# A change to a kernel

A Trainium2 kernel in Tile. Each change is traced through the code before it is run; then its result is given, and at the end why.

## The inputs

From the reference program:

~~~python
D_MODEL = 1024
BATCH = 1
SEQ = 512
DEPTH = 1
GRID_W = 64
CTX_LEN = 256
HEAD_DIM = 64
N_HEADS = 16
N_KV_HEADS = 4
GROUP = N_HEADS // N_KV_HEADS
ATTN_W = N_HEADS * HEAD_DIM
KV_W = N_KV_HEADS * HEAD_DIM
WINDOW = 128
ATTN_BLOCK = 128
ATTN_SCALE = HEAD_DIM ** -0.5
ROPE_BASE = 10000.0
ROPE_PAIRS = HEAD_DIM // 4
POOL_WINDOWS = (2, 4, 8, 16)
N_POOL_GROUPS = len(POOL_WINDOWS)
POOL_W = D_MODEL
POOL_GROUP_W = POOL_W // N_POOL_GROUPS
IN_W = ATTN_W + 2 * KV_W + POOL_W + 2 * D_MODEL
SPLIT_POINTS = (ATTN_W, ATTN_W + KV_W, ATTN_W + 2 * KV_W,
                ATTN_W + 2 * KV_W + POOL_W, ATTN_W + 2 * KV_W + POOL_W + D_MODEL)
N_EXPERTS = 32
TOP_K = 4
D_FF = D_MODEL
SWIGLU_ALPHA = 1.702
SWIGLU_LIMIT = 7.0
EXPERT_BLOCK = 128
NORM_EPS = 1e-5
NEG_INF = -1e30
kernel_name = 'hybrid_dit_gqa_pool_moe_block'
_drawn_inputs = setup_inputs
def setup_inputs(seed: int = 0) -> dict:
    key = jax.random.key(seed)
    ks = jax.random.split(key, 24)
    def nrm(k, shape, scale):
        return jax.random.normal(k, shape, jnp.float32) * scale
    D = D_MODEL
    return {
        'x': nrm(ks[0], (BATCH, SEQ, D), 1.0),
        'c': nrm(ks[1], (BATCH, D), 1.0),
        'ctx': nrm(ks[2], (BATCH, CTX_LEN, D), 1.0),
        'c_ctx': nrm(ks[3], (D,), 1.0),
        'w_ada': nrm(ks[4], (DEPTH, D, 6 * D), 0.5 * D ** -0.5),
        'b_ada': nrm(ks[5], (DEPTH, 6 * D), 0.02),
        'norm1_g': 1.0 + nrm(ks[6], (DEPTH, D), 0.02),
        'norm2_g': 1.0 + nrm(ks[7], (DEPTH, D), 0.02),
        'w_in': nrm(ks[8], (DEPTH, D, IN_W), D ** -0.5),
        'b_in': nrm(ks[9], (DEPTH, IN_W), 0.02),
        'attn_sink': nrm(ks[10], (DEPTH, N_HEADS), 0.5),
        'w_pool': nrm(ks[11], (DEPTH, N_POOL_GROUPS, POOL_GROUP_W, POOL_GROUP_W), POOL_GROUP_W ** -0.5),
        'pool_scale': 1.0 + nrm(ks[12], (DEPTH, POOL_W), 0.02),
        'w_attn_br': nrm(ks[13], (DEPTH, ATTN_W, D), ATTN_W ** -0.5),
        'w_pool_br': nrm(ks[14], (DEPTH, POOL_W, D), POOL_W ** -0.5),
        'w_out': nrm(ks[15], (DEPTH, D, D), D ** -0.5),
        'w_router': nrm(ks[16], (DEPTH, D, N_EXPERTS), D ** -0.5),
        'b_router': nrm(ks[17], (DEPTH, N_EXPERTS), 0.01),
        'w_gu': nrm(ks[18], (DEPTH, N_EXPERTS, D, 2 * D_FF), D ** -0.5),
        'b_gu': nrm(ks[19], (DEPTH, N_EXPERTS, 2 * D_FF), 0.02),
        'w_down': nrm(ks[20], (DEPTH, N_EXPERTS, D_FF, D), D_FF ** -0.5),
        'b_down': nrm(ks[21], (DEPTH, N_EXPERTS, D), 0.02),
        'final_g': 1.0 + nrm(ks[22], (D,), 0.02),
    }
def setup_inputs(seed=0):
    import zlib
    import numpy as np
    out = dict(_drawn_inputs(seed))
    spreads = {}
    factors = {'ctx': 3.335,
     'norm1_g': 8.0,
     'norm2_g': 19.682,
     'b_in': 6.552,
     'attn_sink': 8.0,
     'pool_scale': 7.963,
     'b_router': 48.84,
     'b_gu': 42.091,
     'b_down': 64.0,
     'final_g': 8.326}
    for name, (base, spread) in spreads.items():
        noise = np.random.default_rng([zlib.crc32(name.encode()), seed]).standard_normal(out[name].shape)
        drawn = base * np.exp(spread * noise) if base else spread * noise
        out[name] = __import__('jax').numpy.asarray(drawn.astype(out[name].dtype))
    for name, factor in factors.items():
        out[name] = (out[name] * factor).astype(out[name].dtype)
    return out
~~~

## The kernel

This version passes the check below. Parts that the changes do not touch are left out, as marked.

~~~python
from functools import partial
from contextlib import ExitStack
import numpy as np
import concourse.bass as bass
import concourse.tile as tile
from concourse import mybir
from concourse._compat import with_exitstack
F32 = mybir.dt.float32
F32R = mybir.dt.float32r
BF = mybir.dt.bfloat16
I32 = mybir.dt.int32
U32 = mybir.dt.uint32
AF = mybir.ActivationFunctionType
ALU = mybir.AluOpType
AX = mybir.AxisListType
P = 128
D = 1024
L = 512
LC = 256
KT = D // P
NT = L // P
NTC = LC // P
HD = 64
NKV = 4
GRP = 4
SCALE = HD ** -0.5
EPS = 1e-5
NE = 32
TOPK = 4
CAP = 96
# ... lines 31 to 38 left out
OQ, OK, OV, OU, OGA, OGP = 0, 1024, 1280, 1536, 2560, 3584
# ... lines 40 to 60 left out
def body(ctx, tc, x, c, cx, c_ctx, w_ada, b_ada, norm1_g, norm2_g, w_in, b_in, attn_sink, w_pool,
# ... lines 62 to 70 left out
    w_gu, b_gu, w_down, b_down = w_gu[0], b_gu[0], w_down[0], b_down[0]
    out = out[0]
    cp = ctx.enter_context(tc.tile_pool(name="cp", bufs=1))
    sp = ctx.enter_context(tc.tile_pool(name="sp", bufs=1))
    wk = ctx.enter_context(tc.tile_pool(name="wk", bufs=1))
    ps = ctx.enter_context(tc.tile_pool(name="ps", bufs=1, space=bass.MemoryType.PSUM))
    dp = ctx.enter_context(tc.tile_pool(name="dp", bufs=1, space=bass.MemoryType.DRAM))
    def slot(i, shape, dt, name):
        return sp.tile(shape, dt, tag=f"s{i}", name=name)
    wac = {"i": 0}
    def wa(shape, dt, name, i=None):
# ... lines 82 to 84 left out
        return wk.tile(shape, dt, tag=f"wa{i}", bufs=1, name=name)
    def wb(shape, dt, name):
        return wk.tile(shape, dt, tag="wb", bufs=5, name=name)
    def small(shape, dt, name, bufs=4):
        return wk.tile(shape, dt, tag=f"sm_{name}", bufs=bufs, name=name)
    def ps_s(name):
        return ps.tile([P, 1024], F32, tag="S", bufs=2, name=name)
    def ps_b(tag, name):
        return ps.tile([P, 512], F32, tag=tag, bufs=2 if tag == "PT" else 1, name=name)
    rr = {"i": 0, "tags": ("PT", "PV", "PT", "PJ")}
    def ps_any(name):
        rr["i"] += 1
        return ps_b(rr["tags"][rr["i"] % len(rr["tags"])], name)
    def split(hi, lo, raw, eng="act"):
        if eng == "act":
            act.copy(hi, raw)
        elif eng == "pool":
            pool.tensor_copy(hi, raw)
        else:
            dve.tensor_copy(hi, raw)
        dve.tensor_sub(lo, raw, hi.bitcast(F32))
    def mm3(o, lh, ll, rh, rl, n, last=True, first=True):
        k = 0
        for i in range(n):
            for a, b in ((lh, rh), (ll, rh), (lh, rl)):
                pe.matmul(o, a(i), b(i), start=first and k == 0, stop=last and k == 3 * n - 1)
                k += 1
    jp = cp.tile([P, P], I32, name="jp")
    pool.iota(jp, pattern=[[1, P]], base=0, channel_multiplier=-1)
    ident = cp.tile([P, P], F32, name="ident")
    dve.tensor_scalar(ident, jp, 0.0, None, op0=ALU.is_equal)
    ss = cp.tile([P, 6], F32, name="ss")
# ... lines 117 to 131 stand in the diff
        return lambda k: hx[v][k // 4][:, k % 4, :]
    ring = {"r": 0}
    RD = (9, 10)
    def load_w(src, name):
        raw = slot(RD[ring["r"] % len(RD)], [P, KT, 256], F32, name)
        ring["r"] += 1
        nc.sync.dma_start(raw, src.rearrange("(k p) n -> p k n", p=P))
        return raw
    def hw(shape, dt, name):
        return wk.tile(shape, dt, tag="hw", bufs=4, name=name)
    def halves(raw, m, eng="act"):
        hi = hw([P, KT, P], F32R, "whi")
        lo = hw([P, KT, P], F32R, "wlo")
        split(hi, lo, raw[:, :, m * P:(m + 1) * P], eng)
# ... lines 146 to 154 left out
    ones1 = onesf[0:1, :]
# ... lines 156 to 160 left out
    bv = wk.tile([1, 256], F32, tag="tv", bufs=1, name="bv")
# ... lines 162 to 164 left out
    def roped(pt, off, m, nm, t=None, t2=None):
        if t is None:
            t, t2 = wb([P, L], F32, "rope_t"), wb([P, L], F32, "rope_s")
        act.activation(t, pt, AF.Identity, bias=bcol(off, m), scale=1.0)
# ... lines 169 to 183 left out
    def x_load(i):
        src = x if i < 2 else cx
        r0 = i * 256 if i < 2 else 0
        nc.sync.dma_start(xt[i], src[r0:r0 + 256].rearrange("(t p) n -> p t n", p=P))
    def wada_load(j):
        for part in (1, 0):
            i = (13, 14, 15, "wa", "wa")[(2 * j + 1 - part) % 5]
            raw = wa([P, KT, 256], F32, "wada") if i == "wa" else slot(i, [P, KT, 256], F32, "wada")
            c0 = part * D + j * 256
            nc.sync.dma_start(raw, w_ada[:, c0:c0 + 256].rearrange("(k p) n -> p k n", p=P))
            wad[j, part] = raw
    def norm1(i):
        for j in range(2):
            jk = hw([P, D], F32, "junk")
# ... lines 198 to 202 left out
    def gemv(j):
        raw = wad.pop((j, 1))
# ... lines 205 to 211 left out
        pr = [hw([P, 4, 256], F32, "gemp") for i in range(2)]
        for i in range(2):
            ks = slice(4 * i, 4 * i + 4)
# ... lines 215 to 222 left out
        for part in (1, 0) if j == 0 else (0,):
# ... lines 224 to 233 left out
        mrow, pt, k0 = adt.pop(j), hts[2 * j], 2 * j
# ... lines 235 to 241 left out
        for part in (1, 0):
# ... lines 243 to 251 left out
    def ht(k):
        pt = hts[k] = ps_s("hT")
# ... lines 254 to 256 left out
        pt = hts.pop(k)
# ... lines 258 to 266 left out
    def v_part(j):
        if j == 0:
            vps.extend(ps_b(t, "vps") for t in ("PT", "PT", "PV"))
        for t in range(NT + NTC):
# ... lines 271 to 273 left out
            for k in (2 * j, 2 * j + 1):
                hv = [hxa(v)(k)[:, t * P:(t + 1) * P] if t < NT else hc[v][:, k, (t - NT) * P:(t - NT + 1) * P]
# ... lines 276 to 343 left out
        pt = ps_s("kps")
# ... lines 345 to 367 left out
        pt = ps_b("PJ" if m else "PV", "qps")
# ... lines 369 to 378 left out
    def ada_load(q, s_):
        c0 = 2 * D + q * 256
        raw = slot(s_, [P, KT, 256], F32, "wada2")
# ... lines 382 to 394 left out
    def ada_out(q, raw):
        part, cc = divmod(q, 4)
        o = wb([1, 256], F32, "adab")
        nc.sync.dma_start(o, b_ada[0:1, 2 * D + q * 256:2 * D + (q + 1) * 256])
        pt = ps_b("PT", "adaps")
# ... lines 400 to 402 left out
    def att_scores(S, qs, g, n, h, lo_b, nl):
# ... lines 404 to 406 left out
        for a, b in ((0, min(2, nl)), (2, nl)):
# ... lines 408 to 410 left out
            ks = slice((lo_b + a) * P, (lo_b + b) * P)
# ... lines 412 to 417 left out
    def unit(u):
# ... lines 419 to 421 left out
        return dict(g=g, n=n, lo=lo_b, nl=nl, nk=NTC + nl, W=LC + nl * P,
                    prob=wa([P, GRP, 640], F32, "prob"), den=small([P, GRP], F32, "den"),
                    nm=small([P, GRP], F32, "nm"), es=small([P, GRP], F32, "es"))
# ... lines 425 to 439 left out
    def a_exp(U, h, S):
        hd, W, nmh = GRP * U["g"] + h, U["W"], U["nm"][:, h:h + 1]
        act.activation(U["prob"][:, h, 0:W], S[:, 0:W], AF.Exp, bias=nmh, scale=SCALE,
                       accum_out=U["den"][:, h:h + 1])
# ... lines 444 to 449 left out
        U["ph", j] = wk.tile([P, L], F32R, tag="ph", bufs=3, name="ph")
        act.copy(U["ph", j], U["tp", j])
    def b_lo(U, j):
        pl = wk.tile([P, L], F32R, tag="pl", bufs=3, name="pl")
# ... lines 454 to 459 left out
        vv, ph, pl = U.pop(("pq", j))
# ... lines 461 to 463 left out
        U["tv"] = wk.tile([64, L], F32, tag="tv", bufs=1, name="tv")
        act.copy(U["tv"], U["o"][64:128, :])
    def b_out2(U):
        U["ot"] = wk.tile([P, 2, P], F32, tag="ot", bufs=1, name="ot")
# ... lines 468 to 470 left out
            dve.tensor_add(U["ot"][par * 64:par * 64 + 64], o4[0:64, par], t4[:, par])
# ... lines 472 to 482 left out
    acol = cp.tile([P, 24], F32, name="acol")
# ... lines 484 to 494 left out
            def f():
                z = wb([P, L], F32, "gzt")
                act.activation(z, pt, AF.Identity, bias=bcol(off, m), scale=1.0)
                nc.sync.dma_start(gz[i], z)
# ... lines 499 to 543 left out
        pt = ps_b("PT", "adaps")
# ... lines 545 to 552 left out
        pt = ps_b("PT", "adaT2")
# ... lines 554 to 560 left out
    tiles, srcs = [], []
# ... lines 562 to 588 left out
        def f():
            pool.tensor_sub(lo[:, k], src, hi[:, k].bitcast(F32))
            if part == 1 and m == 1:
                s_load(r + 2)
            wdone[i] = wdone.get(i, 0) + 1
# ... lines 594 to 623 left out
    at = [None] * NKV
# ... lines 625 to 650 left out
        st = stream()
# ... lines 652 to 759 left out
        raw = load_w(w_in[:, OU + g * 256:OU + (g + 1) * 256], "wu_")
        wpr = wk.tile([P, 2, 256], F32, tag="pl", bufs=3, name="wpr")
        nc.sync.dma_start(wpr, w_pool[g].rearrange("(k p) n -> p k n", p=P))
        wph = wk.tile([P, 2, 256], F32R, tag="ph", bufs=3, name="wph")
        wpl = wk.tile([P, 2, 256], F32R, tag="pl", bufs=3, name="wpl")
# ... lines 765 to 794 left out
    g1b, s2b, t2b = rowb[0][:, 0], rowb[0][:, 1], rowb[1][:, 0]
    mg0 = [slot(("17a", "17b")[v], [P, 2, L], F32R, f"mg0{v}") for v in range(2)]
    mg = [slot(18 + i, [P, 2, 2, L], F32R, f"mg{i}") for i in range(2)]
    mgx = [[wk.tile([P, L], F32R, tag=("ph", "pl")[v], bufs=3, name="mgx") for m in range(2)]
           for v in range(2)]
    def mga(k, v):
        if k < 2:
            return mg0[v][:, k, :]
        return mg[k // 2 - 1][:, v, k % 2, :] if k < 6 else mgx[v][k - 6]
# ... lines 804 to 817 left out
    ws, wsh, wor = [None] * 4, [None] * 4, []
# ... lines 819 to 822 left out
        raw = slot(2 + i, [P, KT, 256], F32, "wo")
# ... lines 824 to 831 left out
    raw, braw, sgs = None, br_load(0), br_gate(0)
    adas = {NADA: ada_load(NADA, 2), NADA + 1: ada_load(NADA + 1, 3)}
    for dst, part in ((g1b, 2), (t2b, 3)):
# ... lines 835 to 845 left out
        pt = ps_any("brps")
# ... lines 847 to 871 left out
    if "po" in dbg:
        for g in range(4):
            nc.sync.dma_start(dbg["po"][g], po[g].bitcast(F32))
        for k in range(8):
            for v in range(2):
                nc.sync.dma_start(dbg["mg"][v, :, k, :], mga(k, v).bitcast(F32))
        for i in range(2):
            nc.sync.dma_start(dbg["rowb"][i], rowb[i])
        return
    h2d = dp.tile([L, D], F32, name="h2d")
    acc = dp.tile([L, D], F32, name="acc")
    for j in range(2):
        wo_split(3, j)
# ... lines 885 to 892 stand in the diff
    iota32 = cp.tile([P, NE], F32, name="iota32")
    pool.iota(iota32, pattern=[[1, NE]], base=0, channel_multiplier=0, allow_small_or_imprecise_dtypes=True)
    iota128 = cp.tile([P, P], F32, name="iota128")
    pool.iota(iota128, pattern=[[1, P]], base=1, channel_multiplier=0, allow_small_or_imprecise_dtypes=True)
    pcol = cp.tile([NE, 1], F32, name="pcol")
    pool.iota(pcol, pattern=[[0, 1]], base=0, channel_multiplier=1, allow_small_or_imprecise_dtypes=True)
    tokc = cp.tile([P, NT], F32, name="tokc")
    pool.iota(tokc, pattern=[[P, NT]], base=-int(BIG), channel_multiplier=1,
              allow_small_or_imprecise_dtypes=True)
    lstr = cp.tile([P, P], BF, name="lstr")
    dve.tensor_scalar(lstr, jp, 0.0, None, op0=ALU.is_gt)
    onesb = cp.tile([P, P], BF, name="onesb")
    pool.memset(onesb, 1.0)
    igs = cp.tile([P, NE], I32, name="igs")
    gts = cp.tile([P, NE], F32, name="gts")
    Mb = cp.tile([P, NT, NE], BF, name="Mb")
    G = cp.tile([P, NT, NE], F32, name="G")
    rank1 = cp.tile([P, NT, NE], F32, name="rank1")
    ss4 = cp.tile([P, NT, 4], F32, name="ss4")
    ss2 = cp.tile([P, NT], F32, name="ss2")
    rs2 = cp.tile([P, NT], F32, name="rs2")
    X1, H2, TK = [None] * NT, [None] * NT, [None] * NT
    ht = slot(16, [P, 2, KT, P], F32, "h2T")
    def w_load(t):
        xh = slot(13 + t % 3, [P, 2, D], F32, "xh")
        X1[t], H2[t] = xh[:, 0], xh[:, 1]
        nc.sync.dma_start(X1[t], x[t * P:(t + 1) * P])
# ... lines 920 to 996 stand in the diff
        tmp = wb([P, TOPK, NE], F32, "tabR")
        dve.tensor_mul(tmp, oh4, rank1[:, t, None, :].to_broadcast([P, TOPK, NE]))
# ... lines 999 to 1016 stand in the diff
            tab["ps"] = ps_b("PJ", "tabps")
        for j in range(TOPK):
            pe.matmul(tab["ps"][0:CAP, 0:3 * NE], tab["a", t][:, j, :],
                      tab["b", t][:, j].rearrange("p c e -> p (c e)"),
                      start=t == 0 and j == 0, stop=t == NT - 1 and j == TOPK - 1)
# ... lines 1022 to 1037 stand in the diff
        i = RS[mr["r"] % len(RS)]
        mr["r"] += 1
        raw = wa([P, 2, D], F32, "mw", 1) if i == "wa1" else slot(i, [P, 2, D], F32, "mw")
        nc.sync.dma_start(raw, src)
        return raw
    def hi_tile():
        mr["h"] += 1
        return slot(HS[(mr["h"] - 1) % len(HS)], [P, 2, D], F32R, "mwh")
    def lo_tile():
        mr["l"] += 1
        return slot(LS[(mr["l"] - 1) % len(LS)], [P, 2, D], F32R, "mwl")
    def msplit(raw):
# ... lines 1050 to 1057 stand in the diff
    g2r = hw([P, D], F32, "g2r")
    nc.sync.dma_start(g2r, bc_row(adad[3], D))
    ltok = cp.tile([P, 1], F32, name="ltok")
    def gather(ig):
        xg = xgb[mr["x"] % 2][0:CAP]
        mr["x"] += 1
        pool.indirect_dma_start(out=xg, out_offset=None, in_=h2d,
                                in_offset=bass.IndirectOffsetOnAxis(ap=ig, axis=0),
                                bounds_check=L - 1, oob_is_err=False)
        return xg
    def dyn_gather(dr, dc):
        oh = wk.tile([P, NT, CAP], F32R, tag="ph", bufs=3, name="oh")
        for t in range(NT):
            pool.tensor_scalar(oh[:, t, :], iota128[:, 0:CAP], dr[:, t:t + 1], None, op0=ALU.is_equal)
        sl = ps_b("PT", "slps")
# ... lines 1073 to 1076 left out
        gt = small([P, 1], F32, "gt")[0:CAP]
# ... lines 1078 to 1080 left out
        pt = ps_b("PT", "trps")
# ... lines 1082 to 1084 left out
    def prep_x(xg, i, xT):
        ks = slice(4 * i, 4 * i + 4)
        trans_split(xg[:, i * L:(i + 1) * L], xT[:, 0, ks, :], xT[:, 1, ks, :])
    def new_xT():
        return wa([P, 2, KT, CAP], F32R, "xT", 0)
    def mm_chunk(os_, lhs, w, first, last, by_half=False):
# ... lines 1091 to 1094 left out
        seen, left = set(), [x[3] for x in seq]
        for k, a, b, j in seq:
            left.remove(j)
            pe.matmul(os_[j], lhs(a, k), b[:, k, j * L:(j + 1) * L], start=first and j not in seen,
                      stop=last and j not in left)
            seen.add(j)
    def scatter(y, iscat):
# ... lines 1102 to 1130 stand in the diff
        if isinstance(e, int):
            return src[e, rows, c0:c0 + D].rearrange("(k p) n -> p k n", p=P)
# ... lines 1133 to 1152 stand in the diff
        if kind == "d":
            if first:
                st["dn"] = [ps_b(("PV", "PJ")[q], "dn")[0:CAP] for q in range(2)]
            mm_chunk(st["dn"], lambda a, k: st["aT"][kk // 2][:, a, kk % 2 * 2 + k, :], w, first, last,
                     last and st is ST[-1])
            return
        if first:
            st[kind] = ps_s("gu")[0:CAP, :]
        halves_ = [st[kind][:, j * L:(j + 1) * L] for j in range(2)]
        mm_chunk(halves_, lambda a, k: st["xT"][:, a, 2 * kk + k, :], w, first, False)
        if last:
            for j in range(2):
                st["bias"](halves_[j], (D if kind == "l" else 0) + j * L)
    def f_gm(st):
        gs = slot(13, [P, 2, D], F32, "gs")
# ... lines 1168 to 1185 left out
    def f_y(st, n):
        if n == 0:
            st["y"] = hw([P, D], F32, "y")[0:CAP]
        cs = slice(n * L, (n + 1) * L)
# ... lines 1190 to 1197 left out
    fin = {}
    def fin_load():
        s_ = [RS[i % len(RS)] for i in range(nch - len(RS), nch)]
        fin["free"] = s_[6:]
        fin["y"] = slot(s_[5], [P, 2, D], F32R, "yhl")
        gj = slot(s_[3], [P, 2, D], F32, "fgj")
        fin["g"], fin["j"] = gj[:, 0], gj[:, 1]
        nc.sync.dma_start(fin["g"], bc_row(final_g, D))
        fin["x"] = [wa([P, 2, D], F32, "fx", 1) if i == "wa1" else slot(i, [P, 2, D], F32, "fx")
                    for i in (s_[0], s_[1], s_[2], s_[4])]
    def fx_load():
        for t in range(NT):
            nc.sync.dma_start(fin["x"][t][:, 0], acc[t * P:(t + 1) * P])
    def fin_lo(st, n):
        cs = slice(n * L, (n + 1) * L)
        dve.tensor_sub(fin["y"][0:CAP, 1, cs], st["y"][:, cs], fin["y"][0:CAP, 0, cs].bitcast(F32))
    def fin_add(i, t):
        cs = slice(i * L, (i + 1) * L)
# ... lines 1216 to 1222 stand in the diff
            pool.tensor_mul(xt_[:, 1, cs], xt_[:, 0, cs], fin["g"][:, cs])
    def fin_out():
        xs, ssum = fin["x"], small([P, NT], F32, "fsum", 2)
        dve.reduce_sum(ssum, ss3, axis=AX.X)
        rsqrt(rs3, ssum, NT, "fin")
        for t in (0, 3, 1, 2):
            if t == 3:
                act.activation(xs[t][:, 1], xs[t][:, 1], AF.Copy, scale=rs3[:, t:t + 1])
            else:
                dve.scalar_tensor_tensor(xs[t][:, 1], xs[t][:, 0], rs3[:, t:t + 1], fin["g"], op0=ALU.mult,
                                         op1=ALU.mult)
            nc.sync.dma_start(out[t * P:(t + 1) * P], xs[t][:, 1])
    def fin_rest(first):
        for t in range(2):
            fin_add(0, t)
        if first:
            fin_lo(ST[-1], 1)
# ... lines 1240 to 1244 left out
    ss3 = cp.tile([P, NT, 2], F32, name="ss3")
    rs3 = cp.tile([P, NT], F32, name="rs3")
    def fin_oh():
        it = wk.tile([P, L], F32, tag="pl", bufs=3, name="iota512")
        pool.iota(it, pattern=[[1, L]], base=0, channel_multiplier=0, allow_small_or_imprecise_dtypes=True)
        fin["o"] = wk.tile([P, L], F32R, tag="pl", bufs=3, name="ohT")
# ... lines 1251 to 1257 stand in the diff
            st["xT"] = new_xT()
        prep_x(st["xg"], i, st["xT"])
    lst = cp.tile([P, 2, MAXB], F32, name="lst")
    lsti = cp.tile([1, MAXB + 1], I32, name="lsti")
    lt = {}
    def f_cm():
        lt["p"] = ps_b("PT", "cnt")
        for t in range(NT):
            pe.matmul(lt["p"][0:NE, 0:1], Mb[:, t, :], onesb[:, 0:1], start=t == 0, stop=t == NT - 1)
    def f_cv():
        lw = lt["lw"] = wk.tile([NE, P], F32, tag="ot", bufs=1, name="lw")
        cnt, nb, fl = lw[:, 0:1], lw[:, 1:2], lw[:, 3:3 + NBL]
        dve.tensor_copy(cnt, lt["p"][0:NE, 0:1])
        dve.tensor_scalar(fl, iota32[0:NE, 1:NBL + 1], float(CAP), None, op0=ALU.mult)
        dve.tensor_scalar(fl, fl, cnt, None, op0=ALU.is_lt)
        dve.reduce_sum(nb, fl, axis=AX.X)
# ... lines 1274 to 1279 left out
    def f_sv():
# ... lines 1281 to 1285 left out
        dve.tensor_scalar(d_, iota32[0:NE, 0:MAXB], stt, None, op0=ALU.subtract)
        dve.tensor_scalar(oh_, d_, nb, None, op0=ALU.is_lt)
        dve.scalar_tensor_tensor(oh_, d_, 0.0, oh_, op0=ALU.is_ge, op1=ALU.mult)
        dve.tensor_scalar(lw[:, 64:64 + MAXB], oh_, pcol, None, op0=ALU.mult)
        dve.tensor_scalar(d_, d_, 1.0, float(CAP), op0=ALU.add, op1=ALU.mult)
        dve.tensor_mul(lw[:, 64 + MAXB:64 + 2 * MAXB], d_, oh_)
    def f_lm():
        lt["p"] = ps_b("PT", "lst2")
        pe.matmul(lt["p"][:, 0:2 * MAXB], onesf[0:NE, :], lt["lw"][:, 64:64 + 2 * MAXB], start=True, stop=True)
    def f_lv():
        dve.tensor_copy(lst.rearrange("p a b -> p (a b)"), lt["p"][:, 0:2 * MAXB])
# ... lines 1297 to 1303 stand in the diff
        if e:
            chunks += [(e - 1, "d", kk) for kk in range(4)]
    chunks += [(NE - 1, "d", kk) for kk in range(4)]
    idx = {c: i for i, c in enumerate(chunks)}
    nch = len(chunks)
    raws, spl = {}, {}
    def do_load(c):
        if c < nch:
            raws[c] = mload(chunk_src(*chunks[c]))
    def do_hi(c):
        if c < nch:
            raw = raws.pop(c)
            hi = hi_tile()
            act.copy(hi, raw)
            spl[c] = (hi, raw)
    def do_lo(c, eng=dve):
        if c < nch:
            hi, raw = spl[c]
            lo = lo_tile()
            eng.tensor_sub(lo, raw, hi.bitcast(F32))
            spl[c] = (hi, lo)
    RGE = 12
    due = {}
    def at(c, fn, *a):
        due.setdefault(c, []).append((fn, a))
    for e in range(NE):
        st = ST[e]
        g, l, d = (idx[e, kind, 0] for kind in "gld")
        at(g + 4, f_gm, st), at(g + 4, f_sgm, st), at(g + 5, f_gs, st)
        at(l + 4, f_av, st)
        t0 = idx[e + 1, "g", 0] if e + 1 < NE else l + 4
        at(t0 + 1, f_aT, st, 0), at(t0 + 2, f_aT, st, 1)
        at(d + 4, f_y, st, 0), at(d + 4, f_y, st, 1)
# ... lines 1337 to 1349 stand in the diff
            at(g + 1, f_lm), at(g + 3, f_lv)
        if e == RGE:
            at(g + 1, f_regs)
    at(nch - 6, fin_oh), at(nch - 5, fin_load), at(nch - 2, fx_load)
    LS_ = len(HS) - 1
    with tc.manual_schedule():
        units = [(t, i) for t in range(2) for i in range(4)] + [(t, i) for i in range(2) for t in (2, 3)]
        units += [(t, i) for t in (2, 3) for i in (2, 3)]
        for t in range(3):
# ... lines 1359 to 1452 stand in the diff
            if c < nch:
                e, kind, kk = chunks[c]
                chunk_mm(ST[e], kind, kk, spl.pop(c))
            do_lo(c + LS_)
            do_load(c + LS_ + len(RS))
        fin_rest(True)
        HS, LS, RS = (0, 1), (14, 19), fin["free"]
        mr["r"] = 0
        with tc.For_i(0, lt["n"], 1) as it:
            e = nc.values_load(lsti[0:1, bass.ds(it, 1)], min_val=0, max_val=NE - 1)
            brow = slot(15, [1, 2 * D], F32, "brow")
            nc.sync.dma_start(brow, b_gu[bass.ds(e, 1), :])
            dr = wb([P, NT], F32, "dr")
            thr = wb([P, 1], F32, "thr")
# ... lines 1467 to 1478 left out
            xg, iscat, gt = dyn_gather(dr, dc)
            xT = new_xT()
# ... lines 1481 to 1501 left out
def kernel(**inputs):
# ... lines 1503 to 1508 left out
    for name, a in named:
        arrays[f"in_{name}_dram"] = a
        args.append(nc.dram_tensor(f"in_{name}_dram", a.shape, mybir.dt.from_np(a.dtype),
                                   kind="ExternalInput").ap())
    for i, (shape, dtype) in enumerate(_OUTS):
        dt = mybir.dt.from_np(np.dtype(dtype))
        args.append(nc.dram_tensor(f"out_{i}_dram", shape, dt, kind="ExternalOutput").ap())
# ... lines 1516 to 1519 left out
~~~

## The check

Each version is built for the chip and then run in the instruction-level simulator with its race detector on. The run must end, and the outputs must be finite and agree with the reference within bounds. A version can fail by a data race, a semaphore race, a deadlock, NaN or inf, wrong values, a read of memory that it has not written, or a refusal by the build. The simulator fills memory that was never written with NaN and refuses most reads of bytes that still belong to an earlier tile. Tile gives a tile its slot at its first write; tiles of one tag take their slots in the order in which the code first writes them, while other ready work may be reordered; a deadlock over slots is found when the kernel is built. The race detector takes semaphore waits and drains, with what follows from them, as order. Queue order serves between TensorE's matmuls and transposes, except in the row-tile case below; on another engine it does not order a compute instruction's write after an earlier compute instruction's read, whatever the distance. It also counts as data races, when nothing orders them, two engines on one PSUM bank and 32-partition quadrant, reads included; two matmuls from different row tiles of one tiling mode into one bank and quadrant; and two Pool instructions in which different Q7 cores both read or both write the same 16 partitions, the cores being counted from each operand's start partition. A wait on an engine's compute instruction covers its earlier compute instructions. Most reads of SBUF or PSUM bytes last written under another tensor's name are refused, padding included.

## Change 1, to the kernel above

~~~diff
--- before.py
+++ after.py
@@ -117,15 +117,19 @@
     rs = cp.tile([P, 6], F32, name="rs")
     half = cp.tile([P, 6], F32, name="half")
     pool.memset(half, -0.5)
-    def rsqrt(o, s, n, nm):
+    def rsqrt_a(o, s, n):
         v = small([P, 6], F32, "rv", 2)
-        t = small([P, 6], F32, "rt", 2)
         dve.tensor_scalar(v[:, :n], s, 1.0 / D, EPS, op0=ALU.mult, op1=ALU.add)
         pool.tensor_tensor(o, v[:, :n], half[:, :n], op=ALU.pow)
+        return v
+    def rsqrt_b(o, v, n):
+        t = small([P, 6], F32, "rt", 2)
         dve.tensor_mul(t[:, :n], o, o)
         dve.tensor_mul(t[:, :n], t[:, :n], v[:, :n])
         dve.tensor_scalar(t[:, :n], t[:, :n], -0.5, 1.5, op0=ALU.mult, op1=ALU.add)
         dve.tensor_mul(o, o, t[:, :n])
+    def rsqrt(o, s, n, nm):
+        rsqrt_b(o, rsqrt_a(o, s, n), n)
     hx = [[slot(2 * v + i, [P, 4, L], F32R, f"hx{v}{i}") for i in range(2)] for v in range(2)]
     hc = [slot(4 + v, [P, KT, LC], F32R, f"hc{v}") for v in range(2)]
     def hxa(v):
@@ -885,8 +889,14 @@
     n2row = hw([P, D], F32, "n2row")
     wr = hw([P, KT, NE], F32, "wr")
     nc.sync.dma_start(wr, w_router.rearrange("(k p) e -> p k e", p=P))
-    br = cp.tile([NE, 1], F32, name="br")
-    nc.sync.dma_start(br, b_router.rearrange("o e -> e o"))
+    br = cp.tile([1, NE], F32, name="br")
+    nc.sync.dma_start(br, b_router)
+    lcon = cp.tile([P, NE], F32, name="lcon")
+    pt = ps_any("lcps")
+    for k in range(KT):
+        pe.matmul(pt[:, 0:NE], acol[:, 8 + k:9 + k].to_broadcast([P, P]), wr[:, k, :], start=k == 0, stop=False)
+    pe.matmul(pt[:, 0:NE], ones1, br, start=False, stop=True)
+    act.copy(lcon, pt[:, 0:NE])
     dve.tensor_scalar(s2b, s2b, 1.0, None, op0=ALU.add)
     nc.sync.dma_start(n2row, bc_row(norm2_g[0], D))
     dve.tensor_mul(s2b, s2b, n2row)
@@ -920,77 +930,75 @@
     def n2_s(t, i):
         cs = slice(i * 256, (i + 1) * 256)
         dve.tensor_mul(H2[t][:, cs], X1[t][:, cs], s2b[:, cs])
-    def w_out_q(t, i, late=False):
-        ts, cs = slice(t * P, (t + 1) * P), slice(i * 256, (i + 1) * 256)
+    def w_out_mm(t, i):
+        ts = slice(t * P, (t + 1) * P)
+        pt = ps_any("ops")[:, 0:256]
+        mm3(pt, lambda k: mga(k, 0)[:, ts], lambda k: mga(k, 1)[:, ts],
+            lambda k: wsh[i][:, k, :], lambda k: ws[i][:, k, :], KT)
+        return pt
+    def w_out_v(t, i, pt):
+        cs = slice(i * 256, (i + 1) * 256)
         x1, h2 = X1[t], H2[t]
-        pt = ps_any("ops")
-        mm3(pt[:, 0:256], lambda k: mga(k, 0)[:, ts], lambda k: mga(k, 1)[:, ts],
-            lambda k: wsh[i][:, k, :], lambda k: ws[i][:, k, :], KT)
-        dve.tensor_mul(h2[:, cs], pt[:, 0:256], g1b[:, cs])
+        dve.tensor_mul(h2[:, cs], pt, g1b[:, cs])
         dve.tensor_add(x1[:, cs], x1[:, cs], h2[:, cs])
-        jk = wb([P, 256], F32, "jk")
+        jk = wk.tile([P, 256], F32, tag="tv", bufs=1, name="jk")
         act.activation(jk, x1[:, cs], AF.Square, accum_out=ss4[:, t, i:i + 1])
-        if not late:
-            n2_s(t, i)
-    def n2_r(t):
+        dve.tensor_mul(h2[:, cs], x1[:, cs], s2b[:, cs])
+    def n2_ra(t):
         dve.reduce_sum(ss2[:, t:t + 1], ss4[:, t, :], axis=AX.X)
-        rsqrt(rs2[:, t:t + 1], ss2[:, t:t + 1], 1, f"n2_{t}")
-    def n2_h(t):
-        h2 = H2[t]
-        for i in range(2):
-            cs = slice(i * L, (i + 1) * L)
-            dve.scalar_tensor_tensor(h2[:, cs], h2[:, cs], rs2[:, t:t + 1], t2b[:, cs], op0=ALU.mult,
-                                     op1=ALU.add)
+        TK[t] = rsqrt_a(rs2[:, t:t + 1], ss2[:, t:t + 1], 1)
+    def n2_rb(t):
+        rsqrt_b(rs2[:, t:t + 1], TK[t], 1)
+    def n2_h(t, i):
+        h2, cs = H2[t], slice(i * L, (i + 1) * L)
+        dve.scalar_tensor_tensor(h2[:, cs], h2[:, cs], rs2[:, t:t + 1], t2b[:, cs], op0=ALU.mult,
+                                 op1=ALU.add)
     def h2_out(t):
-        nc.sync.dma_start(h2d[t * P:(t + 1) * P], H2[t])
+        pool.dma_start(h2d[t * P:(t + 1) * P], H2[t])
     def acc_out(t):
-        nc.sync.dma_start(acc[t * P:(t + 1) * P], X1[t])
-    def h2tr(t):
-        h2, hv = H2[t], ht[:, t % 2]
-        for i in range(2):
-            pt = ps_s("h2ps")[:, 0:L]
-            for k in range(4):
-                pe.transpose(pt[:, k * P:(k + 1) * P], h2[:, (4 * i + k) * P:(4 * i + k + 1) * P], ident)
-            act.copy(hv[:, 4 * i:4 * i + 4, :].rearrange("p k t -> p (k t)"), pt)
-    def lgt(t):
-        hv = ht[:, t % 2]
-        pl_ = ps_any("lgps")
-        for k in range(KT):
-            pe.matmul(pl_[0:NE, 0:P], wr[:, k, :], hv[:, k, :], start=k == 0, stop=k == KT - 1)
-        lt_ = wk.tile([NE, P], F32, tag="ot", bufs=1, name="lgT")
-        act.activation(lt_, pl_[0:NE, 0:P], AF.Identity, bias=br, scale=1.0)
-        TK[t] = pl_, lt_
-    def lgt_t(t):
-        pl_, lt_ = TK[t]
-        pe.transpose(pl_[:, P:P + NE], lt_, ident[0:NE, 0:NE])
-        lg = pl_[:, P:P + NE]
+        pool.dma_start(acc[t * P:(t + 1) * P], X1[t])
+    rps = {}
+    def h2tr(t, i):
+        pt = ps_any("h2ps")[:, 0:256]
+        for k in range(2):
+            pe.transpose(pt[:, k * P:(k + 1) * P], H2[t][:, (2 * i + k) * P:(2 * i + k + 1) * P], ident)
+        act.copy(ht[:, t % 2, 2 * i:2 * i + 2, :].rearrange("p k t -> p (k t)"), pt)
+    def lgt(t, i):
+        if "lg" not in rps:
+            rps["lg"] = ps_s("lgps")
+        for k in (2 * i, 2 * i + 1):
+            pe.matmul(rps["lg"][:, t % 2 * L:t % 2 * L + NE], ht[:, t % 2, k, :], wr[:, k, :], start=k == 0,
+                      stop=k == KT - 1)
+    def lg_fin(t):
+        lg = small([P, NE], F32, "lg", 2)
+        dve.scalar_tensor_tensor(lg, rps["lg"][:, t % 2 * L:t % 2 * L + NE], rs2[:, t:t + 1], lcon, op0=ALU.mult,
+                                 op1=ALU.add)
         if "lg" in dbg:
             nc.sync.dma_start(dbg["lg"][t * P:(t + 1) * P], lg)
         TK[t] = lg
-    def topk(*ts):
-        a, b, n = ts[0], ts[-1] + 1, len(ts)
-        v8 = small([P, 2, 8], F32, "v8", 2)[:, 0:n]
-        i8 = small([P, 2, 8], U32, "i8", 2)[:, 0:n]
-        for k, t in enumerate(ts):
-            dve.max(v8[:, k], TK[t])
-            dve.max_index(i8[:, k], v8[:, k], TK[t])
-        nv = small([P, 2], F32, "nv", 2)[:, 0:n]
-        dve.tensor_scalar(nv, v8[:, :, 0], -1.0, None, op0=ALU.mult)
-        ex = small([P, 2, TOPK], F32, "ex", 2)[:, 0:n]
-        sm = small([P, 2], F32, "sm", 2)[:, 0:n]
-        for k in range(n):
-            act.activation(ex[:, k], v8[:, k, 0:TOPK], AF.Exp, bias=nv[:, k:k + 1], scale=1.0,
-                           accum_out=sm[:, k:k + 1])
-        oh4 = wb([P, 2, TOPK, NE], F32, "oh4")[:, 0:n]
-        for k in range(n):
-            dve.tensor_tensor(oh4[:, k], iota32[:, None, :].to_broadcast([P, TOPK, NE]),
-                              i8[:, k, 0:TOPK, None].to_broadcast([P, TOPK, NE]), op=ALU.is_equal)
+    def topk(t):
+        lg = TK[t]
+        v8 = small([P, 8], F32, "v8", 2)
+        i8 = small([P, 8], U32, "i8", 2)
+        dve.max(v8, lg)
+        dve.max_index(i8, v8, lg)
+        oh4 = wb([P, TOPK, NE], F32, "oh4")
+        dve.tensor_tensor(oh4, iota32[:, None, :].to_broadcast([P, TOPK, NE]),
+                          i8[:, 0:TOPK, None].to_broadcast([P, TOPK, NE]), op=ALU.is_equal)
         with nc.allow_low_precision(reason="sums of zeros and ones up to 4 are exact in bfloat16"):
-            dve.reduce_sum(Mb[:, a:b, :], oh4.rearrange("p t j e -> p t e j"), axis=AX.X)
-        TK[a] = (a, b, n, sm, ex, oh4)
+            dve.reduce_sum(Mb[:, t, :], oh4.rearrange("p j e -> p e j"), axis=AX.X)
+        TK[t] = v8, oh4
+    def topw(t):
+        v8, oh4 = TK[t]
+        nv = small([P, 1], F32, "nv", 2)
+        dve.tensor_scalar(nv, v8[:, 0:1], -1.0, None, op0=ALU.mult)
+        ex = small([P, TOPK], F32, "ex", 2)
+        sm = small([P, 1], F32, "sm", 2)
+        act.activation(ex, v8[:, 0:TOPK], AF.Exp, bias=nv, scale=1.0, accum_out=sm)
+        TK[t] = sm, ex, oh4
     tab = {}
-    def tab_rank(t, eng):
-        oh4 = TK[t][5][:, 0]
+    def tab_rank(t):
+        oh4 = TK[t][2]
         bt = tab["b", t] = wb([P, TOPK, 3, NE], F32R, "tabB")
         dve.tensor_scalar(bt[:, :, 0, :], oh4, tokc[:, t:t + 1], None, op0=ALU.mult)
         rj = small([P, TOPK], F32, "rj", 2)
@@ -999,18 +1007,16 @@
         dve.reduce_sum(rj, tmp, axis=AX.X)
         at_ = tab["a", t] = wb([P, TOPK, CAP], F32R, "tabA")
         for j in range(TOPK):
-            eng.tensor_scalar(at_[:, j, :], iota128[:, 0:CAP], rj[:, j:j + 1], None, op0=ALU.is_equal)
+            dve.tensor_scalar(at_[:, j, :], iota128[:, 0:CAP], rj[:, j:j + 1], None, op0=ALU.is_equal)
     def gates(t):
-        a, b, n, sm, ex, oh4 = TK[t]
+        sm, ex, oh4 = TK[t]
         dve.reciprocal(sm, sm)
-        dve.tensor_mul(ex, ex, sm[:, :, None].to_broadcast([P, n, TOPK]))
-        dve.tensor_mul(oh4, oh4, ex[:, :, :, None].to_broadcast([P, n, TOPK, NE]))
+        dve.tensor_scalar(ex, ex, sm, None, op0=ALU.mult)
+        dve.tensor_mul(oh4, oh4, ex[:, :, None].to_broadcast([P, TOPK, NE]))
         bt = tab["b", t]
-        dve.tensor_copy(bt[:, :, 1, :], oh4[:, 0])
-        dve.tensor_sub(bt[:, :, 2, :], oh4[:, 0], bt[:, :, 1, :].bitcast(F32))
-    def gates_g(t):
-        a, b, n, sm, ex, oh4 = TK[t]
-        dve.reduce_sum(G[:, a:b, :], oh4.rearrange("p t j e -> p t e j"), axis=AX.X)
+        dve.tensor_copy(bt[:, :, 1, :], oh4)
+        dve.tensor_sub(bt[:, :, 2, :], oh4, bt[:, :, 1, :].bitcast(F32))
+        dve.reduce_sum(G[:, t, :], oh4.rearrange("p j e -> p e j"), axis=AX.X)
     def tab_mm(t):
         if t == 0:
             rr["tags"] = ("PT", "PV", "PT")
@@ -1022,16 +1028,32 @@
     def tab_out():
         o = tab["ps"][0:CAP, 0:3 * NE].rearrange("p (c e) -> p c e", c=3)
         dve.tensor_scalar(igs[0:CAP], o[:, 0, :], BIG, None, op0=ALU.add)
-    def tab_gt():
-        o = tab["ps"][0:CAP, 0:3 * NE].rearrange("p (c e) -> p c e", c=3)
         dve.reduce_sum(gts[0:CAP], o[:, 1:3, :].rearrange("p c e -> p e c"), axis=AX.X)
         dve.tensor_scalar(ltok[0:CAP], o[:, 0, NE - 1:NE], BIG, None, op0=ALU.add)
-    def rnk(t):
-        pr = ps_any("rkps")
+    def rnk_mm(t):
+        pr = rps["r"] = ps_any("rkps")[:, 0:NE]
         for tt in range(t):
-            pe.matmul(pr[:, 0:NE], onesb, Mb[:, tt, :], start=tt == 0, stop=False)
-        pe.matmul(pr[:, 0:NE], lstr, Mb[:, t, :], start=t == 0, stop=True)
-        dve.scalar_tensor_tensor(rank1[:, t, :], pr[:, 0:NE], 1.0, Mb[:, t, :], op0=ALU.add, op1=ALU.mult)
+            pe.matmul(pr, onesb, Mb[:, tt, :], start=tt == 0, stop=False)
+        pe.matmul(pr, lstr, Mb[:, t, :], start=t == 0, stop=True)
+    def rnk_v(t):
+        dve.scalar_tensor_tensor(rank1[:, t, :], rps["r"], 1.0, Mb[:, t, :],
+                                 op0=ALU.add, op1=ALU.mult)
+        if "oh" not in rps:
+            rps["oh"] = wk.tile([P, 2, CAP], F32, tag="ph", bufs=3, name="oh0")
+        dve.tensor_scalar(rps["oh"][:, t % 2], iota128[:, 0:CAP], rank1[:, t, 0:1], None, op0=ALU.is_equal)
+    def x0_mm(t):
+        if t == 0:
+            rps["x"] = ps_s("x0")
+        for k in range(KT):
+            c = k // 4 * L + k % 4 * CAP
+            pe.matmul(rps["x"][:, c:c + CAP], H2[t][:, k * P:(k + 1) * P], rps["oh"][:, t % 2],
+                      start=t == 0 and k % 4 == 0, stop=t == NT - 1 and k % 4 == 3)
+    def x0_out():
+        xT = ST[0]["xT"] = new_xT()
+        for i in range(2):
+            ks = slice(4 * i, 4 * i + 4)
+            split(xT[:, 0, ks, :], xT[:, 1, ks, :],
+                  rps["x"][:, i * L:i * L + 4 * CAP].rearrange("p (k s) -> p k s", k=4))
     RS, HS, LS = (9, 10, 4, 5, 6, 3, 2, "wa1"), (7, 0, 1, 18), (14, 19, 16)
     mr = {"r": 0, "h": 0, "l": 0, "x": 0}
     def mload(src):
@@ -1050,8 +1072,8 @@
         hi, lo = hi_tile(), lo_tile()
         split(hi, lo, raw)
         return hi, lo
-    selm = cp.tile([P, NE], F32R, name="selm")
-    dve.tensor_add(selm, ident[:, 0:NE], ident[:, NE:2 * NE])
+    selm = cp.tile([P, 2 * NE], F32R, name="selm")
+    dve.tensor_add(selm, ident[:, 0:2 * NE], ident[:, 2 * NE:])
     xgb = [hw([P, D], F32, f"xgb{i}") for i in range(2)]
     for i in range(2):
         pool.memset(xgb[i][0:CAP], 0.0)
@@ -1102,29 +1124,29 @@
         pool.indirect_dma_start(out=acc, out_offset=bass.IndirectOffsetOnAxis(ap=iscat, axis=0),
                                 in_=y, in_offset=None, bounds_check=L - 1, oob_is_err=False,
                                 compute_op=ALU.add)
-    bdn = []
-    idt = cp.tile([P, NT], I32, name="idt")
-    pool.iota(idt, pattern=[[P, NT]], base=0, channel_multiplier=1)
     abt = {}
     def f_gT():
-        for i in range(2):
-            bdn.append(wk.tile([NE, L], F32, tag="pl", bufs=3, name="bdn"))
-            nc.sync.dma_start(bdn[i], b_down[:, i * L:(i + 1) * L])
-        abt["gT"] = wk.tile([NE, L], F32, tag="pl", bufs=3, name="gT")
+        g = abt["g"] = hw([P, NT, 3, NE], F32R, "gs3")
+        dve.tensor_copy(g[:, :, 0, :], G)
+        dve.tensor_sub(g[:, :, 1, :], G, g[:, :, 0, :].bitcast(F32))
+        dve.tensor_copy(g[:, :, 2, :], g[:, :, 0, :].bitcast(F32))
+    def f_gTt():
         pt = ps_b("PT", "gTps")
         for t in range(NT):
-            pe.transpose(pt[0:NE, t * P:(t + 1) * P], G[:, t, :], ident)
-        act.copy(abt["gT"], pt[0:NE, :])
-    def f_abm(t, i):
-        pt = ps_b("PT", "abps")
-        pe.matmul(pt, abt["gT"][:, t * P:(t + 1) * P], bdn[i], start=True, stop=True)
-        abt["ps"] = pt
-    def f_abv(t, i):
-        if i == 0:
-            abt["y"] = hw([P, D], F32, "y")
-        dve.tensor_mul(abt["y"][:, i * L:(i + 1) * L], abt["ps"], g2r[:, i * L:(i + 1) * L])
-        if i:
-            scatter(abt["y"], idt[:, t:t + 1])
+            pe.transpose(pt[0:3 * NE, t * P:(t + 1) * P],
+                         abt["g"][:, t].rearrange("p c e -> p (c e)").bitcast(F32), ident)
+        abt["gT"] = wk.tile([3 * NE, L], F32R, tag="pl", bufs=3, name="gT")
+        act.copy(abt["gT"], pt[0:3 * NE, :])
+    def f_bd(i):
+        raw = abt["raw", i] = wk.tile([3 * NE, L], F32, tag="pl", bufs=3, name="bdr")
+        for c in range(3):
+            nc.sync.dma_start(raw[c * NE:(c + 1) * NE], b_down[:, i * L:(i + 1) * L])
+    def f_bdv(i):
+        raw = abt["raw", i]
+        b3 = abt["b", i] = wk.tile([3 * NE, L], F32R, tag="ph", bufs=3, name="bd3")
+        dve.tensor_mul(raw, raw, g2r[0:3 * NE, i * L:(i + 1) * L])
+        dve.tensor_copy(b3, raw)
+        dve.tensor_sub(b3[2 * NE:], raw[2 * NE:], b3[2 * NE:].bitcast(F32))
     def chunk_src(e, kind, kk):
         src, c0 = (w_down, 0) if kind == "d" else (w_gu, D if kind == "l" else 0)
         rows = slice(kk * 256, (kk + 1) * 256)
@@ -1133,20 +1155,22 @@
         return src[bass.ds(e, 1), rows, c0:c0 + D].rearrange("o (k p) n -> p (o k) n", p=P)
     bg = {}
     def bg_load():
-        bg["r"] = slot(18, [P, 2 * D], F32, "bgr")
-        pool.memset(bg["r"][2 * NE:], 0.0)
-        for i in range(2):
-            nc.sync.dma_start(bg["r"][i * NE:(i + 1) * NE, :], b_gu)
+        bg["r"] = hw([P, D], F32, "bgr")
+        for v in range(2):
+            for part in range(2):
+                r0 = (2 * v + part) * NE
+                nc.sync.dma_start(bg["r"][r0:r0 + NE, :], b_gu[:, part * D:(part + 1) * D])
     def bg_hi():
-        bg["h"] = slot(15, [P, 2 * D], F32R, "bgh")
+        bg["h"] = slot(15, [P, D], F32R, "bgh")
         act.copy(bg["h"], bg["r"])
     def bg_lo():
-        hl = slice(NE, 2 * NE)
+        hl = slice(2 * NE, 4 * NE)
         dve.tensor_sub(bg["h"][hl], bg["r"][hl], bg["h"][hl].bitcast(F32))
     def sbias(e):
         def f(o, c0):
-            pe.matmul(o, selm[:, e:e + 1].to_broadcast([P, CAP]), bg["h"][:, c0:c0 + L], start=False,
-                      stop=True)
+            part, c1 = divmod(c0, D)
+            pe.matmul(o, selm[:, part * NE + e:part * NE + e + 1].to_broadcast([P, CAP]), bg["h"][:, c1:c1 + L],
+                      start=False, stop=True)
         return f
     def chunk_mm(st, kind, kk, w):
         first, last = kk == 0, kk == 3
@@ -1216,7 +1240,8 @@
         pt = ps_s("fin")[:, 0:L] if t % 2 else ps_b("PT", "fin")
         xt_ = fin["x"][t]
         for v in range(2):
-            pe.matmul(pt, fin["o"][0:CAP, t * P:(t + 1) * P], fin["y"][0:CAP, v, cs], start=v == 0, stop=v == 1)
+            pe.matmul(pt, fin["o"][0:CAP, t * P:(t + 1) * P], fin["y"][0:CAP, v, cs], start=v == 0, stop=False)
+        pe.matmul(pt, abt["gT"][:, t * P:(t + 1) * P], abt["b", i], start=False, stop=True)
         dve.tensor_add(xt_[:, 0, cs], xt_[:, 0, cs], pt)
         act.activation(fin["j"][:, cs], xt_[:, 0, cs], AF.Square, accum_out=ss3[:, t, i:i + 1])
         if t == 3:
@@ -1251,7 +1276,6 @@
         dve.tensor_scalar(fin["o"][0:CAP], it[0:CAP], ltok[0:CAP], None, op0=ALU.is_equal)
     def f_gather(e):
         st = ST[e]
-        st["iscat"], st["gt"] = igs[0:CAP, e:e + 1], gts[0:CAP, e:e + 1]
         st["xg"] = gather(st["iscat"])
     def f_x(st, i):
         if i == 0:
@@ -1297,7 +1321,7 @@
         dve.tensor_copy(lsti[:, 0:MAXB], lt["p"][0:1, 0:MAXB])
     def f_regs():
         lt["n"] = nc.values_load(lsti[0:1, MAXB:MAXB + 1], min_val=0, max_val=MAXB)
-    ST = [dict(bias=sbias(e)) for e in range(NE)]
+    ST = [dict(bias=sbias(e), iscat=igs[0:CAP, e:e + 1], gt=gts[0:CAP, e:e + 1]) for e in range(NE)]
     chunks = []
     for e in range(NE):
         chunks += [(e, kind, kk) for kind in "gl" for kk in range(4)]
@@ -1337,13 +1361,12 @@
         if e + 1 < NE:
             x0 = idx[e - 1, "d", 0] if e else l + 4
             at(x0 + (1 if e else 0), f_x, ST[e + 1], 0), at(x0 + (2 if e else 0), f_x, ST[e + 1], 1)
-        if e + 2 < NE:
+        if e and e + 2 < NE:
             at(g + 3, f_gather, e + 2)
-        if e == 1:
-            at(g + 1, f_gT)
-        if 2 <= e < 2 + NT:
-            at(g + 1, f_abm, e - 2, 0), at(g + 3, f_abv, e - 2, 0)
-            at(l + 1, f_abm, e - 2, 1), at(l + 3, f_abv, e - 2, 1)
+        if e in (2, 4):
+            at(g + 1, f_bd, e // 2 - 1), at(l + 3, f_bdv, e // 2 - 1)
+        if e == 6:
+            at(g + 1, f_gT), at(l + 1, f_gTt)
         if e == 8:
             at(g + 1, f_cm), at(g + 3, f_cv), at(l + 1, f_sm), at(l + 3, f_sv)
         if e == 9:
@@ -1359,94 +1382,83 @@
             w_load(t)
         for c in range(2):
             do_load(c)
+        after = {
+            3: [(n2_ra, 0), (n2_rb, 0)],
+            4: [(n2_h, 0, 0), (n2_h, 0, 1), (acc_out, 0), (h2_out, 0)],
+            5: [(lg_fin, 0), (topk, 0), (topw, 0)],
+            6: [(rnk_mm, 0), (rnk_v, 0), (tab_rank, 0)],
+            7: [(x0_mm, 0), (n2_ra, 1), (gates, 0), (n2_rb, 1), (w_load, 3)],
+            8: [(tab_mm, 0), (n2_h, 1, 0), (n2_h, 1, 1), (acc_out, 1), (h2_out, 1)],
+            9: [(lg_fin, 1), (topk, 1), (topw, 1), (do_load, 2), (do_load, 3)],
+            10: [(rnk_mm, 1), (rnk_v, 1), (tab_rank, 1)],
+            11: [(x0_mm, 1), (gates, 1), (do_load, 4), (do_hi, 0)],
+            12: [(tab_mm, 1), (do_lo, 0)],
+            13: [(n2_ra, 2), (n2_rb, 2)],
+        }
         for q, (t, i) in enumerate(units):
-            w_out_q(t, i, q >= 14)
-            if q in (3, 7):
-                n2_r(t)
-                n2_h(t)
-                acc_out(t)
-                h2_out(t)
-            if q == 5:
-                h2tr(0)
-            if q == 7:
-                lgt(0)
-                w_load(3)
-            if q == 8:
-                lgt_t(0)
-                topk(0)
-            if q == 9:
-                h2tr(1)
-                do_load(2)
-                do_load(3)
-            if q == 10:
-                rnk(0)
-                tab_rank(0, pool)
-                gates(0)
-                gates_g(0)
-            if q == 11:
-                lgt(1)
-                do_load(4)
-                do_hi(0)
-                do_lo(0, pool)
-            if q == 12:
-                lgt_t(1)
-                topk(1)
-            if q == 13:
-                rnk(1)
-                n2_r(2)
-                tab_rank(1, pool)
-                gates(1)
-                gates_g(1)
+            pt = w_out_mm(t, i)
             if q == 14:
-                n2_h(2)
-                do_load(5)
-                do_load(6)
-        acc_out(2)
-        h2_out(2)
-        h2tr(2)
-        n2_r(3)
-        n2_s(3, 2)
-        n2_s(3, 3)
-        n2_h(3)
-        h2_out(3)
+                h2tr(*units[13])
+            w_out_v(t, i, pt)
+            if 1 <= q <= 13:
+                h2tr(*units[q - 1])
+            if 2 <= q <= 14:
+                lgt(*units[q - 2])
+            if q == 14:
+                lgt(*units[13])
+                lg_fin(2)
+                topk(2)
+                n2_h(2, 0)
+                n2_h(2, 1)
+            for f, *a in after.get(q, []):
+                f(*a)
+        n2_ra(3)
+        rnk_mm(2)
+        rnk_v(2)
+        h2tr(*units[14])
+        lgt(*units[14])
+        h2tr(*units[15])
+        lgt(*units[15])
+        do_load(5)
+        do_load(6)
         bg_load()
+        n2_rb(3)
+        lg_fin(3)
+        topk(3)
+        do_hi(1)
+        x0_mm(2)
+        n2_h(3, 0)
+        rnk_mm(3)
+        rnk_v(3)
+        n2_h(3, 1)
+        x0_mm(3)
+        for t in (2, 3):
+            acc_out(t)
+            h2_out(t)
         do_load(7)
         do_load(8)
-        do_hi(1)
-        do_lo(1, pool)
-        tab_mm(0)
-        tab_mm(1)
-        lgt(2)
-        h2tr(3)
-        lgt_t(2)
-        topk(2)
-        lgt(3)
-        rnk(2)
-        tab_rank(2, pool)
+        topw(2)
+        topw(3)
+        do_hi(2)
+        tab_rank(2)
+        x0_out()
+        do_lo(1)
         gates(2)
-        lgt_t(3)
-        topk(3)
-        do_hi(2)
-        rnk(3)
+        tab_rank(3)
+        do_load(9)
+        do_lo(2)
+        gates(3)
         tab_mm(2)
-        tab_rank(3, dve)
-        gates(3)
-        tab_mm(3)
-        tab_out()
-        f_gather(0)
-        f_gather(1)
-        do_load(9)
-        acc_out(3)
-        bg_hi()
-        tab_gt()
-        do_lo(2)
-        gates_g(2)
-        gates_g(3)
-        for i in range(2):
-            f_x(ST[0], i)
-        bg_lo()
         do_load(10)
         for c in range(nch + 1):
+            if c == 1:
+                tab_mm(3)
+                tab_out()
+                f_gather(1)
+                f_gather(2)
+                bg_hi()
+            if c == 2:
+                bg_lo()
             do_hi(c + LS_)
             for fn, a in due.pop(c, []):
                 fn(*a)
~~~

### Trace

1. The diff in order:
 - `rsqrt` becomes `rsqrt_a` and `rsqrt_b` (tags `sm_rv`, `sm_rt`).
 - `br` becomes `[1, NE]`; `lcon` is built from `acol[:, 8:16]`, `wr` and `br` in a `ps_any` bank.
 - `w_out_q` becomes `w_out_mm` and `w_out_v`; `jk` moves to tag `tv`; `acc_out` and `h2_out` move to the Pool queue.
 - `h2tr` transposes unnormalised `H2` in quarters; `lgt` gathers logits in one `S` tile; `lg_fin` scales them.
 - `topk`, `topw`, `gates` are recut for one token tile each.
 - `rnk_v` makes `oh0` (tag `ph`); `x0_mm` and `x0_out` build expert 0's `xT` by matmul.
 - `selm` widens to 64 columns; `bgr` moves from slot 18 to `hw` and is packed in four row blocks.
 - The b_down term moves from scatters to a matmul in `fin_add`, using `gT` (`pl`) and `bd3` (`ph`).
 - The gather schedule, the unit loop and the tail are rewritten.

2. Does `lgt` see the right `H2`? It needs `x1*s2b` before `n2_h` rewrites it in place. For t=0, units 0..3, the last `h2tr(units[3])` is at q=4, printed before `after[4]` runs `n2_h(0, 0)`. For t=1, `h2tr(units[7])` is at q=8, again before its `n2_h`. For t=2, units 8, 10, 12 and 13: unit 12 at q=13, unit 13 early at q=14, `n2_h(2, ...)` later at q=14. For t=3, units 9 and 11 at q=10 and 12, units 14 and 15 in the tail, before `n2_h(3, 0)`. Every half is untouched when transposed.

3. Algebra: h2 = rs·(x1·s2b) + t2, so logits = rs·((x1·s2b)@wr) + t2@wr + b. `lg_fin` multiplies by `rs2` and adds `lcon`. `lcon` needs `acol[:, 8:16]` to be shift 2 in column form. The lines writing `acol` are left out; 24 columns are three parts of 8, and g1, t2, s2 in ada order put t2 at 8..15. Nothing printed contradicts it. `br` is read from `b_router` in its own [1, 32] layout, which the old `"o e -> e o"` confirms.

4. PSUM bits of `rps["lg"]`. Columns `t % 2 * L` start banks 0 and 1 of the tile. `start=k == 0` comes once per t, and t=2 restarts bank 0 at q=10, after `lg_fin(0)` at q=5. t=2 and t=3 interleave in different banks, so neither clears the other. `ht[:, t % 2]` follows the same parity.

5. `x0_mm`: could a start wipe neighbours? c = 0, 96, 192, 288, then 512, 608, 704, 800; 288+96=384 stays in its bank. Start is set only for t=0, k=0 and k=4. The PSUM page says a first matmul clears the whole bank's bits and later ones overwrite where clear, so k=1..3 overwrite at t=0 and t=1..3 add. All outputs cover 128 partitions. Sum over tokens of H2[token, feature]·(rank1==s+1) gives feature × slot, the `xT` layout. `n2_h` at q=4, q=8, q=14 and in the tail precedes x0_mm(0..3). `oh0[:, 0]` is rewritten by `rnk_v(2)` after x0_mm(0), a tracked WAR.

6. `S` has two buffers: `lg` until `lg_fin(3)`, `x0` from q=7 to `x0_out`. `h2tr` no longer uses `S`. The first `chunk_mm` finds both released. The `ps_any` tiles: at q=14 the `w_out` tile and one `h2tr` tile are live, successive entries of ("PT", "PV", "PT"), with two PT buffers. `PJ` stays with `tab["ps"]` until c=1; the first "d" chunk is c=16.

7. `wb` has five buffers. Tail order: oh4_2, oh4_3, B2, R2, A2, then `gates(2)` frees oh4_2; B3, R3, A3. At A3 the live ones are oh4_3, B2, A2, B3, and R3 is already reduced. Would strict rotation block R3 behind oh4_3? Tag `hw` answers: `xgb0`, `xgb1`, `g2r` stay live while successive `y` tiles take one remaining slot, which rotation could not give. Allocation takes any free slot, so no cycle.

8. `hw`: n2row, wr, xgb0, xgb1, g2r, then `bgr`. `bgr` can take wr's slot only after the last `lgt`; `lgt(*units[15])` is printed before `bg_load()`. `bgr` ends at c=2. `abt["g"]` at c=69 follows y of expert 4 (c=68) and ends at c=73, before y of expert 5 at c=80.

9. Slots. `w_load(3)` takes slot 13 at q=7 after x0_mm(0), acc_out(0), h2_out(0). `do_lo(0)` takes 14 at q=12, after x0_mm(1). `do_lo(1)` takes 19 after the last `w_out_mm`; `do_lo(2)` takes 16 after the last `lgt`. `do_hi(3)` takes 18 at c=0. `bg_hi` takes 15 after H2[2]'s last reads. `do_load(8)`, (9), (10) reuse 9, 10, 4 after their `do_lo`.

10. Bias packing. Rows 0..63 hold hi of parts g and l, 64..127 the same data, made lo by `bg_lo`. `selm[r, c]` is one for r=c and r=c+64. Column part·32+e picks hi and lo of that half. The first use is chunk 3, after c=2. Four DMAs write all 128 rows.

11. Gathers: gather(1) goes to xgb0, gather(2) to xgb1 at c=1. f_x(ST[1]) at c=8 precedes gather(3) at c=11; f_x(ST[2]) at 17, 18 precedes gather(4) at 23. `iscat` and `gt` are views whose `igs` and `gts` are written by `tab_out` before use. h2d writes on the Pool queue are not ordered by that queue, as the DMA page states; h2d and acc are Tile tiles, so completion waits are made.

12. b_down: gT rows are hi, lo, hi; bd3 rows are hi, hi, lo. Product: hi·hi + lo·hi + hi·lo. K is 96 with F32R on both sides, produced by `act.copy` and `dve`. bdr copies are loaded whole (rows 0..95) and scaled by `g2r`. `ph`: mgx two plus oh0 makes three; later bd3 two leave one for the loop's `oh`. `pl`: gT, iota512, ohT fit three. In `fin_add` the added matmul continues a started group of the same columns.

13. TK hand-offs: v from `rsqrt_a` is consumed by `n2_rb` before `lg_fin` replaces it; `topw(2)` and `topw(3)` run before `tab_rank`. `v8`, `ex`, `sm` hold t=2 and t=3 in two buffers. `x0_out` has ACT and VectorE on separate banks except where the subtraction waits for `hi`.

14. Nothing printed leads to a failure. The riskiest new access is the packed accumulation in `rps["x"]`, closed by `start=t == 0 and k % 4 == 0`. Left unseen is the content of `acol[:, 8:16]`. The forecast is a pass.

Verdict before the run: it passes the check (chance of passing: 77 in 100).

### Result

The version passed the check. It also gave the right result on a Trainium2 chip.

## Why change 1 passed

A near version deadlocked:

~~~text
DeadlockException: Deadlock detected!
Tile mwh_5828 (needed by I-5829, InstTensorCopy from kernel.py::1339) is waiting for a slot of tag 's18' of pool 'sp' (bufs=1); all of that tag's slots are held by bgr_5711.
Tile mw_5845 (needed by I-5846, InstDMACopy from kernel.py::1063) is waiting for a slot of tag 's5' of pool 'sp' (bufs=1); all of that tag's slots are held by mw_5411.
If the tiles on a line above must be live at the same time, raise bufs= for their tag or give some of them another tag.
  line 1525, in kernel: with tile.TileContext(nc) as tc:
~~~

From that version to this one (the hunks that bear on the fault; 7 others are left out):

~~~diff
--- before.py
+++ after.py
@@ -1156,18 +1156,20 @@
     bg = {}
     def bg_load():
-        bg["r"] = slot(18, [P, 2 * D], F32, "bgr")
-        pool.memset(bg["r"][2 * NE:], 0.0)
-        for i in range(2):
-            nc.sync.dma_start(bg["r"][i * NE:(i + 1) * NE, :], b_gu)
+        bg["r"] = hw([P, D], F32, "bgr")
+        for v in range(2):
+            for part in range(2):
+                r0 = (2 * v + part) * NE
+                nc.sync.dma_start(bg["r"][r0:r0 + NE, :], b_gu[:, part * D:(part + 1) * D])
     def bg_hi():
-        bg["h"] = slot(15, [P, 2 * D], F32R, "bgh")
+        bg["h"] = slot(15, [P, D], F32R, "bgh")
         act.copy(bg["h"], bg["r"])
     def bg_lo():
-        hl = slice(NE, 2 * NE)
+        hl = slice(2 * NE, 4 * NE)
         dve.tensor_sub(bg["h"][hl], bg["r"][hl], bg["h"][hl].bitcast(F32))
     def sbias(e):
         def f(o, c0):
-            pe.matmul(o, selm[:, e:e + 1].to_broadcast([P, CAP]), bg["h"][:, c0:c0 + L], start=False,
-                      stop=True)
+            part, c1 = divmod(c0, D)
+            pe.matmul(o, selm[:, part * NE + e:part * NE + e + 1].to_broadcast([P, CAP]), bg["h"][:, c1:c1 + L],
+                      start=False, stop=True)
         return f
     def chunk_mm(st, kind, kk, w):
@@ -1445,5 +1447,4 @@
         tab_rank(3)
         do_load(9)
-        bg_hi()
         do_lo(2)
         gates(3)
@@ -1456,4 +1457,6 @@
                 f_gather(1)
                 f_gather(2)
+                bg_hi()
+            if c == 2:
                 bg_lo()
             do_hi(c + LS_)
~~~

The easiest place to break was slot 18. `HS = (7, 0, 1, 18)` and `LS_ = len(HS) - 1`, which is 3, so `do_hi(c + LS_)` at c=0 copies chunk 3 into slot 18. Any tile there must have had its last reader issued earlier.

The near version kept `bgr` in slot 18 and ran `bg_lo()`, its last reader, inside `if c == 1:`. The copy for chunk 3 therefore waits for `bgr`. `bg_lo` stands behind that trip, after `do_lo(3)` on VectorE, which needs chunk 3's hi tile. The message names the first wait: `mwh_5828` on s18, held by `bgr_5711`. Its second line follows: `do_load(11)` needs slot 5, whose raw chunk 3 (likely `mw_5411`) is freed only by `do_lo(3)`. That the scheduler could not issue `bg_lo` ahead of the blocked work is inferred from the message.

Here `bg["r"] = hw([P, D], F32, "bgr")` takes `bgr` out of slot 18. It takes the `hw` slot that `wr` leaves, since `lgt(*units[15])` precedes `bg_load()`. So `bg_hi` at c=1 and `bg_lo` at c=2 may come late, still before the first `st["bias"]` use at chunk 3. The kernel before the change also had `bgr` in slot 18, but ran `bg_lo()` before the chunk loop.

The check's text says that a tile gets its slot at its first write and that a deadlock over slots is found at the build; that a slot is freed only after its tile's last reader is read from the message's "held by" and the lines that differ.

The trace in hindsight. Steps 8 and 9 decided it together: `bgr` goes to `hw`, "only after the last `lgt`", and "`do_hi(3)` takes 18 at c=0". Neither joins the two facts or asks who else could hold slot 18 at c=0, so the real risk was recorded rather than tested, and step 14 named the packed accumulation in `rps["x"]` as the riskiest access instead. The recount of units, slots, c values, `wb` tiles and `hw` lifetimes agrees with the code. Step 3 rested on left-out lines for `acol[:, 8:16]`, and step 7 inferred that any free slot serves. The result settles the first by correct values, and shows that the `wb` order builds.

To carry over. When a staging tile's last reader moves into a loop whose ring reuses fixed slots, find the trip on which the ring first claims that tile's slot and check that the last reader is issued before it.
